# A change to a kernel

A Trainium2 kernel in raw Bass. Each change is traced through the code before it is run; then its result is given, and at the end why.

## The inputs

From the reference program:

~~~python
D_MODEL = 1024
BATCH = 1
SEQ = 2048
DEPTH = 1
CHUNK = 64
Q_BLOCK = 128
EPS = 1e-6
NEG_INF = -1e30
ATT_HEADS = 8
ATT_KV_HEADS = 2
ATT_HEAD_DIM = 64
ATT_Q_WIDTH = ATT_HEADS * ATT_HEAD_DIM
ATT_KV_WIDTH = ATT_KV_HEADS * ATT_HEAD_DIM
IDX_HEADS = 8
IDX_DIM = 32
TOPK_MAX = 256
ROPE_THETA = 500000.0
ROPE_FRACTION = 4
MLSTM_HEADS = 4
MLSTM_HEAD_DIM = 128
MLSTM_WIDTH = MLSTM_HEADS * MLSTM_HEAD_DIM
CONV_WIDTH = 4
N_GROUPS = 4
EXPERTS_PER_GROUP = 8
N_EXPERTS = N_GROUPS * EXPERTS_PER_GROUP
TOP_K_EXPERTS = 2
D_EXPERT = 512
MOE_BLOCK = 128
SPLIT_SIZES = (ATT_Q_WIDTH, ATT_KV_WIDTH, ATT_KV_WIDTH,
               IDX_HEADS * IDX_DIM, IDX_DIM, IDX_HEADS,
               MLSTM_WIDTH, MLSTM_WIDTH, MLSTM_WIDTH, MLSTM_WIDTH,
               MLSTM_HEADS, MLSTM_HEADS,
               D_MODEL, D_MODEL)
D_IN_PROJ = sum(SPLIT_SIZES)
kernel_name = 'hybrid_dsa_mlstm_hmoe_block'
~~~

The reference program's inputs, by name, type and shape:

~~~text
x: float32 [1, 2048, 1024]
positions: int32 [1, 2048]
g_norm_mix: float32 [1, 1024]
w_in: float32 [1, 1024, 5168]
g_q_att: float32 [1, 64]
g_k_att: float32 [1, 64]
w_conv_mlstm: float32 [1, 4, 1024]
b_conv_mlstm: float32 [1, 1024]
b_igate: float32 [1, 4]
b_fgate: float32 [1, 4]
g_norm_mlstm_out: float32 [1, 512]
w_proj_att: float32 [1, 512, 1024]
w_proj_mlstm: float32 [1, 512, 1024]
w_out: float32 [1, 1024, 1024]
g_norm_moe: float32 [1, 1024]
w_router_group: float32 [1, 1024, 4]
b_router_group: float32 [1, 4]
w_router_expert: float32 [1, 1024, 32]
b_router_expert: float32 [1, 32]
w_exp_gate: float32 [1, 32, 1024, 512]
w_exp_up: float32 [1, 32, 1024, 512]
w_exp_down: float32 [1, 32, 512, 1024]
~~~

## The kernel

This version passes the check below. Parts that the changes do not touch are left out, as marked.

~~~python
import math
from contextlib import ExitStack
import concourse.bass as bass
from concourse import mybir
import numpy as np
F32 = mybir.dt.float32
F32R = mybir.dt.float32r
BF16 = mybir.dt.bfloat16
I32 = mybir.dt.int32
U32 = mybir.dt.uint32
ALU = mybir.AluOpType
ACT = mybir.ActivationFunctionType
AX = mybir.AxisListType
P = 128
SEQ, DM = 2048, 1024
NT = SEQ // P
KT = DM // P
NCH = SEQ // 512
# ... lines 19 to 25 left out
MH, MD = 4, 128
NG, EG, DE = 4, 8, 512
NE = NG * EG
# ... lines 29 to 36 left out
NBLK = 63
SLOTS = NBLK * P
# ... lines 39 to 41 left out
class Steps:
    def __init__(self, eng, sem):
        self.eng, self.sem, self.done, self.at, self.k = eng, sem, 0, 0, 0
    def __call__(self, ins):
        ins.then_inc(self.sem, 1)
        self.k += 1
        self.eng.wait_ge(self.sem, self.at + (self.done + self.k))
    def body(self, at):
        self.at, self.k = at, 0
    def end(self, trips, per):
        assert self.k == per, (self.k, per)
        self.done, self.at, self.k = self.done + trips * per, 0, 0
class Prog:
# ... lines 55 to 57 left out
        self.kind = scratch_kind
    def sw_sem(self, name, primed=False):
        s = self.nc.alloc_semaphore(name)
        if primed:
            row = self.dram(name + "_row", (P, NT), I32)
            self.nc.gpsimd.dma_start(row, self.i["positions"]).then_inc(s, PRIMED)
            self.nc.gpsimd.wait_ge(s, PRIMED)
        return s
    def semaphores(self, c, prefix="", from_start=""):
        nc, held, first = self.nc, [], from_start.split()
        def release():
            nc.clear_and_free_semaphores(held)
            nc.all_engine_barrier()
        def sem(name):
            held.append(nc.alloc_semaphore(prefix + name))
            if name in first:
                nc.gpsimd.sem_inc(held[-1], START)
            return held[-1]
        c.callback(release)
        return sem
    def dram(self, name, shape, dt=F32):
        kw = {} if self.kind == "Internal" else {"kind": self.kind}
        self.d[name] = self.nc.dram_tensor(name, shape, dt, **kw).ap()
        return self.d[name]
def hold(eng, held):
    eng.sem_inc(held, 1)
# ... lines 84 to 86 left out
    nc.gpsimd.affine_select(out=tile, in_=tile, compare_op=ALU.not_equal, fill=1.0, base=0,
                            pattern=[[-1, P]], channel_multiplier=1).then_inc(sem, 1)
def rope_freqs():
# ... lines 90 to 96 stand in the diff
    ORDER = [4, 5, 6, 7, 0, 1, 2, 3]
    LASTM = NGRP * KT - 1
    with ExitStack() as c:
        sb = lambda n, s, d=F32: c.enter_context(nc.sbuf_tensor("o_" + n, s, d))
        sem = pg.semaphores(c, "o_")
        y_hi, y_lo = sb("y_hi", [P, 8, W], F32R), sb("y_lo", [P, 8, W], F32R)
        YR, REC = sb("y", [P, 4, W]), sb("inverse", [P, 4, W])
        PR = sb("p", [P, 2, 8, P])
        p_hi, p_lo = sb("p_hi", [P, 2, 8, P], F32R), sb("p_lo", [P, 2, 8, P], F32R)
        w_hi, w_lo = sb("w_hi", [P, KT, DM], F32R), sb("w_lo", [P, KT, DM], F32R)
        gt = sb("gate", [P, 2, 2, W])
        m_hi, m_lo = sb("m_hi", [P, KT, W], F32R), sb("m_lo", [P, KT, W], F32R)
        MR = sb("m", [P, 2, W])
        X, XN, XT, SQ = sb("x", [P, 2, DM]), sb("xn", [P, 2, DM]), sb("xT", [P, KT, P]), sb("sq", [P, DM], BF16)
# ... lines 111 to 120 left out
        g_in = [sem(f"gate_in{b}") for b in range(2)]
        w_in = [pg.sw_sem(f"o_w_in{k}") for k in range(2)]
        x_in = [sem(f"x_in{b}") for b in range(2)]
        st1 = [pg.sw_sem(f"x1_stored{b}") for b in range(2)]
        stn = [pg.sw_sem(f"xn_stored{b}") for b in range(2)]
        (consts, setup, sum_in, rec_ok, rec_st, rec_in, n_ok, yh, yl, ph, pl, wh, wl) = (sem(n) for n in (
# ... lines 127 to 132 left out
        def _(sp):
# ... lines 134 to 140 left out
            def gates(u):
# ... lines 142 to 144 left out
                sp.dma_start(gt[:, b, :, :], pg.d["projT"][C_GA:C_GA + 2 * DM, g * W:(g + 1) * W].rearrange("(z r) n -> r z n", z=2)[m * P:(m + 1) * P]
                             ).then_inc(g_in[b], 16)
# ... lines 147 to 162 left out
            def residual(t):
# ... lines 164 to 166 left out
                sp.dma_start(X[:, t % 2, :], i["x"][t * P:(t + 1) * P, :]).then_inc(x_in[t % 2], 16)
# ... lines 168 to 176 left out
            for g in range(NGRP):
                for m in range(KT):
# ... lines 179 to 182 left out
                    if u == 1:
                        sp.dma_start(G[:, :], i["g_norm_moe"].partition_broadcast(P)).then_inc(consts, 16)
                        sp.dma_start(WR[:, :, 0:NG], i["w_router_group"].rearrange("(k p) n -> p k n", p=P)).then_inc(consts, 16)
                        sp.dma_start(WR[:, :, NG:NR], i["w_router_expert"].rearrange("(k p) n -> p k n", p=P)).then_inc(consts, 16)
                        sp.dma_start(BI[:, 0, 0:NG], i["b_router_group"].partition_broadcast(P)).then_inc(consts, 16)
                        sp.dma_start(BI[:, 0, NG:NR], i["b_router_expert"].partition_broadcast(P)).then_inc(consts, 16)
# ... lines 189 to 285 left out
        def _(dve):
# ... lines 287 to 298 left out
            def rows(g, at):
                for x in at:
                    k = ORDER[x]
                    dve.wait_ge(yh, 8 * g + x + 1)
                    raw = REC[:, k, :] if k < 4 else YR[:, k - 4, :]
# ... lines 304 to 324 left out
            def logits(t):
                dve.wait_ge(lg_ps, t + 1)
                v.tensor_copy(LG[:, t, :], pr[:, 0:NR]).then_inc(lg_ok, 1)
            def output(t):
# ... lines 329 to 331 left out
                v.scalar_tensor_tensor(out=X[:, b, :], in0=po[:, :], scalar=0.5, in1=X[:, b, :], op0=ALU.mult, op1=ALU.add).then_inc(x1_ok, 1)
# ... lines 333 to 346 left out
            for g in range(NGRP):
                for m in range(KT):
# ... lines 349 to 353 left out
                    if g == 0:
                        dve.wait_ge(wh, m + 1)
                        v.tensor_tensor(w_lo[:, m, :], X[:, m % 2, :], w_hi[:, m, :].bitcast(F32), ALU.subtract).then_inc(wl, 1)
# ... lines 357 to 371 left out
        def _(pe):
# ... lines 373 to 419 left out
            pe.wait_ge(setup, 2)
# ... lines 421 to 427 left out
            transposes(NT - 1, 0)
            transposes(NT - 1, 1)
# ... lines 430 to 445 stand in the diff
        BE = sb("be", [1, LAST + 1], I32)
        IDN = sb("ident", [P, P])
        psX = c.enter_context(nc.psum_tensor("e_pX", [P, KT, P], F32))
# ... lines 449 to 457 stand in the diff
            nonlocal at
            size = math.prod(shape)
            at += size
            axes = " ".join("abcd"[:len(shape)])
            return room[:, at - size:at].rearrange(f"p ({axes}) -> p {axes}", **dict(zip("abcd", shape)))
        sel, OH, T2 = carve(NT, NG, EG), carve(2, NT, NE), carve(2, NT, NE)
        og, ge, pr4 = (carve(NT, NG) for _ in range(3))
        il, il2, o1, o2, pr8 = (carve(NT, EG) for _ in range(5))
# ... lines 466 to 476 stand in the diff
        hot = XG[:, 0, :].bitcast(BF16)[:, 0:2 * NT * NBLK].rearrange("p (s b) -> p s b", b=NBLK)
        w_in = [sem(f"w{u}") for u in range(NU)]
# ... lines 479 to 488 stand in the diff
                             "hh_ok", "hl_ok", "y_ps", "ya_ok", "yv_ok"))
        ix_ok = sem("ix_ok")
        x_in, y_st = pg.sw_sem("e_x_in"), pg.sw_sem("e_y_st", primed=True)
        block = c.enter_context(nc.Block())
        wg, wu, wd = i["w_exp_gate"], i["w_exp_up"], i["w_exp_down"]
        def blocks_in_use(eng):
            eng.wait_ge(be_ok, 1)
            return (eng.value_load(BE[0:1, USED:USED + 1], min_val=2 * NT, max_val=NBLK),
                    eng.value_load(BE[0:1, LAST:LAST + 1], min_val=2 * NT - 1, max_val=NBLK - 1))
        @block.sync
        def _(sp):
            def load_gate_up(e, cond, last=None):
                for u in range(KT):
                    if last is not None:
                        sp.wait_ge(gl, last * KT + (u + 1))
                        hold(sp, held)
                    sp.dma_start(raw[:, u, 0:DE], wg[bass.ds(e, 1), u * P:(u + 1) * P, :].rearrange("o p n -> (o p) n"), **cond).then_inc(w_in[u], 16)
                    sp.dma_start(raw[:, u, DE:2 * DE], wu[bass.ds(e, 1), u * P:(u + 1) * P, :].rearrange("o p n -> (o p) n"), **cond).then_inc(w_in[u], 16)
            def load_down(e, cond, last=None):
                for k in range(KH):
                    if last is not None:
                        sp.wait_ge(dl, last * KH + (k + 1))
                        hold(sp, held)
                    sp.dma_start(raw[:, KT + k, :], wd[bass.ds(e, 1), k * P:(k + 1) * P, :].rearrange("o p n -> (o p) n"), **cond).then_inc(w_in[KT + k], 16)
# ... lines 513 to 534 stand in the diff
            for k in range(KH):
                sp.wait_ge(w_in[KT + k], 16 * used)
                hold(sp, held)
        @block.gpsimd
        def _(pool):
            g = nc.gpsimd
            g.iota(w4i[:, 0, :], [[-1, NG]], base=NG, channel_multiplier=0)
# ... lines 542 to 544 left out
            g.iota(ci[:, :], [[1, P]], base=0, channel_multiplier=0).then_inc(r_set, 1)
# ... lines 546 to 551 left out
            identity(nc, pool, IDN[:, :], setup)
            pool.wait_ge(hot_ok, 1)
            g.tensor_tensor(in_blk[:, :, 1, :], hot, tf[:, :, :].broadcast_to([P, 2 * NT, NBLK]), ALU.mult).then_inc(blk_ok, 1)
            used, end = blocks_in_use(pool)
            def gather(n, b):
                pool.indirect_dma_start(XG[:, b, :], None, pg.d["xn"], bass.IndirectOffsetOnAxis(ix[:, b:b + 1].bitcast(U32), 0)).then_inc(x_in, 16)
            def indices(n, b):
# ... lines 559 to 605 stand in the diff
            pe.wait_ge(cnt_in, 1)
            nc.tensor.matmul(psY[:, 0:512], lt[:, :], OB[:, :, :].rearrange("p t e -> p (t e)"), start=True, stop=True)
            nc.tensor.matmul(psY[:, 512:1024], ones[:, :], OB[:, :, :].rearrange("p t e -> p (t e)"), start=True, stop=True).then_inc(cnt_ps, 1)
            pe.wait_ge(setup, 2)
            pe.wait_ge(ef_in, 1)
            nc.tensor.matmul(psH[0:1, 0, :], ef[:, :], IDN[:, :], start=True, stop=True).then_inc(ef_ps, 1)
            pe.wait_ge(blk_ok, 2)
# ... lines 613 to 618 left out
            used, end = blocks_in_use(pe)
# ... lines 620 to 625 left out
            def gate_up(n):
                pe.wait_ge(xl_ok, n + 1)
                pe.wait_ge(h_ok, n)
                for k in range(KT):
                    pe.wait_ge(gl, n * KT + (k + 1))
# ... lines 631 to 635 left out
            def hidden_t(n):
                pe.wait_ge(h_ok, n + 1)
# ... lines 638 to 640 left out
            def down(n):
# ... lines 642 to 644 left out
                for k in range(KH):
                    pe.wait_ge(dl, n * KH + (k + 1))
# ... lines 647 to 654 left out
            def next_block(n, b):
                hidden_t(n - 1)
                gate_up(n)
                rows_t(n + 1, b)
                down(n - 1)
            with pe.Fori(0, NBLK // 2) as t:
                n = 2 * t + 1
                with pe.If(n < used):
                    next_block(n, 0)
                    with pe.If(n + 1 < used):
                        next_block(n + 1, 1)
            hidden_t(end)
            down(end)
        @block.scalar
        def _(act):
# ... lines 670 to 672 left out
            nc.scalar.activation(xp[:, :, :], df[:, :, :], ACT.Exp).then_inc(ex_ok, 1)
            for u in range(EARLY):
# ... lines 675 to 681 stand in the diff
                act.wait_ge(gu_ps, n * KT)
                nc.scalar.copy(x_hi[:, :, :], psX[:, :, :]).then_inc(xh_ok, 1)
            def gate_up_weights(n, lo, hi, first=False):
                for u in range(lo, hi):
                    act.wait_ge(w_in[u], 32 * n + 32)
                    if not first:
                        act.wait_ge(gu_ps, (n - 1) * KT + (u + 1))
                    nc.scalar.copy(w_hi[:, u, :], raw[:, u, :]).then_inc(gh, 1)
            def gate(n):
                act.wait_ge(gu_ps, n * KT + KT)
                act.wait_ge(h_ok, n)
                nc.scalar.activation(SG[:, :], psG[:, 0, :], ACT.Silu).then_inc(sg_ok, 1)
            def down_operands(n):
# ... lines 695 to 697 left out
                for k in range(KH):
                    act.wait_ge(w_in[KT + k], 16 * n + 16)
                    nc.scalar.copy(w_hi[:, KT + k, :], raw[:, KT + k, :]).then_inc(dh, 1)
            def result(n):
                act.wait_ge(y_ps, n + 1 + START)
                act.wait_ge(y_st, 16 * n + PRIMED)
                nc.scalar.copy(Y[:, 0:512], psY[:, 0:512]).then_inc(ya_ok, 1)
# ... lines 705 to 711 left out
            def next_block(n):
                down_operands(n - 1)
                gate_up_weights(n + 1, 0, EARLY)
                gate(n)
                rows(n + 1)
                gate_up_weights(n + 1, EARLY, KT)
                result(n - 1)
            with act.Fori(0, NBLK // 2) as t:
                n = 2 * t + 1
                with act.If(n < used):
                    next_block(n)
                    with act.If(n + 1 < used):
# ... lines 724 to 734 stand in the diff
            v = nc.vector
            dve.wait_ge(r_set, 1)
            v.tensor_copy(w4[:, :, :], w4i[:, :, :])
# ... lines 738 to 744 stand in the diff
                n = x.shape[2]
                s(v.tensor_reduce(m[:, :, 0], x, AX.X, ALU.max))
                s(v.tensor_tensor(pri, x, m.broadcast_to([P, NT, n]), ALU.is_equal))
                s(v.tensor_tensor(pri, pri, w.broadcast_to([P, NT, n]), ALU.mult))
                s(v.tensor_reduce(mt[:, :, 0], pri, AX.X, ALU.max))
                s(v.tensor_tensor(hot, pri, mt[:, :, :].broadcast_to([P, NT, n]), ALU.is_equal))
            first_max(groups, gm[:, :, :], og, pr4, w4[:, :, :])
            v.tensor_tensor(ge, groups, gm[:, :, :].broadcast_to([P, NT, NG]), ALU.subtract).then_inc(ex_in, 1)
            s(v.tensor_tensor(sel, LG[:, :, NG:NR].rearrange("p t (g e) -> p t g e", e=EG),
# ... lines 754 to 783 left out
            v.tensor_scalar(le[:, :], be[:, :], pf[:, :], 0.0, ALU.is_le, ALU.add, accum_out=ef[:, :]).then_inc(ef_in, 1)
# ... lines 785 to 792 left out
            v.tensor_tensor(hot, BLf[:, :, :].broadcast_to([P, 2 * NT, NBLK]), cf[:, :, 0:NBLK].broadcast_to([P, 2 * NT, NBLK]), ALU.is_equal).then_inc(hot_ok, 1)
            s(v.scalar_tensor_tensor(out=ROWf[:, :, :], in0=BLf[:, :, :], scalar=-float(P), in1=SLf[:, :, :], op0=ALU.mult, op1=ALU.add))
            for k in range(2):
                part = slice(k * NT, (k + 1) * NT)
                v.tensor_tensor(in_row[:, part, :], ROWf[:, part, :].broadcast_to([P, NT, P]), cf[:, :, :].broadcast_to([P, NT, P]), ALU.is_equal
                                ).then_inc(row_ok, 1)
            dve.wait_ge(ef_ps, 1)
            v.tensor_scalar(BE[:, 0:NBLK], psH[0:1, 0, 0:NBLK], float(NE - 1), None, ALU.min)
# ... lines 801 to 811 stand in the diff
            used, end = blocks_in_use(dve)
            def rows(n):
                dve.wait_ge(xh_ok, n + 1)
                nc.vector.tensor_tensor(x_lo[:, :, :], psX[:, :, :], x_hi[:, :, :].bitcast(F32), ALU.subtract).then_inc(xl_ok, 1)
            def gate_up_weights(n, lo, hi):
# ... lines 817 to 826 stand in the diff
                for k in range(KH):
                    dve.wait_ge(dh, n * KH + (k + 1))
                    nc.vector.tensor_tensor(w_lo[:, KT + k, :], raw[:, KT + k, :], w_hi[:, KT + k, :].bitcast(F32), ALU.subtract).then_inc(dl, 1)
            def result(n):
                dve.wait_ge(y_ps, n + 1 + START)
                dve.wait_ge(y_st, 16 * n + PRIMED)
                nc.vector.tensor_copy(Y[:, 512:], psY[:, 512:]).then_inc(yv_ok, 1)
# ... lines 834 to 866 stand in the diff
    out["b_igate"] = np.repeat(out["b_igate"], NT).reshape(MH * NT, 1)
    out["b_fgate"] = np.repeat(out["b_fgate"], NT).reshape(MH * NT, 1)
    out["w_conv_mlstm"] = np.ascontiguousarray(out["w_conv_mlstm"].reshape(CONV, 2 * MH, P).transpose(2, 0, 1))
    out["b_conv_mlstm"] = np.ascontiguousarray(out["b_conv_mlstm"].reshape(2 * MH, P).T)
# ... lines 871 to 891 left out
        sem = pg.semaphores(c)
        w_v = i["w_in"].rearrange("(k p) n -> p k n", p=P)
        head_operands(pg, c, sem, h_hi, h_lo, w_v, w_raw, w_hi, w_lo)
def head_operands(pg, c, sem, h_hi, h_lo, w_v, w_raw, w_hi, w_lo):
    nc, i = pg.nc, pg.i
    sb = lambda n, s, d=F32: c.enter_context(nc.sbuf_tensor("a_" + n, s, d))
    TAB, CE = sb("tables", [P, 4, SEQ]), sb("expanded", [P, 2, 4, P])
    X, T1, T2, SQ = sb("x", [P, 3, 512]), sb("t1", [P, 2, 512]), sb("t2", [P, 512]), sb("sq", [P, 3, 512])
# ... lines 900 to 908 left out
    (loads, setup, sin_arg, sin_ok, ce_ok, wh_ok, wl_ok, unit_ok, x_ok, ev_ok, t1_ok, rot_ok, t2_ok, aux_ps, aux_ok, y_ok, hi_ok, lo_ok, own_v, own_p) = (
        sem("a_" + n) for n in ("loads", "setup", "sin_arg", "sin_ok", "expanded_ok", "w_hi_ok", "w_lo_ok", "unit_ok", "x_ok", "unit_out_ok", "t1_ok",
# ... lines 911 to 917 left out
    XT = 8
# ... lines 919 to 922 left out
    w_in, consts, ident_ok, eps_ok, table_ok = (sem(n) for n in ("w_in", "p1_consts", "p1_ident", "p1_eps", "p1_table"))
# ... lines 924 to 936 left out
    def _(sp):
        def load(m):
            tile = ORDER[m] if m < HEAD else m
            sp.wait_ge(wl_ok, m)
            sp.dma_start(w_raw[:, :, :], w_v[:, :, tile * P:(tile + 1) * P]).then_inc(w_in, 16)
        def store(u):
            tile, q = ORDER[u // NCH], u % NCH
            if u >= ROPED:
                sp.wait_ge(aux_ok, u + 9)
                sp.dma_start(pg.d["v"][:, 4 * q:4 * q + 4, :, :], T1[:, u % 2, :].rearrange("p (t v d) -> p t v d", v=AKV, d=AD)).then_inc(v_st[u % 2], 16)
                return
            sp.wait_ge(hi_ok, u + 1)
            sp.wait_ge(lo_ok, u + 1)
            for s, part in enumerate((HI, LO)):
                if u < IDX:
                    out = pg.d["iq_parts"][s, (tile - 6) * P:(tile - 5) * P, cols(q)]
                elif u < KEY:
                    out = pg.d["ik_parts"][s, :, cols(q)]
                elif tile == 4:
                    out = pg.d["k_parts"][s, :, cols(q)]
                else:
                    out = pg.d["q_parts"][s, tile * P:(tile + 1) * P, cols(q)]
                rows = ID if IDX <= u < KEY else P
                sp.dma_start(out, part[0:rows, u % 2, :].bitcast(F32)).then_inc(hl_st[u % 2], 16)
# ... lines 961 to 969 left out
        sp.dma_start(w_raw[:, :, :], w_v[:, :, ORDER[0] * P:(ORDER[0] + 1) * P]).then_inc(w_in, 16)
        for t in range(4, XT):
            tokens(t)
        sp.dma_start(pos_i[:, :], i["positions"]).then_inc(loads, 16)
        for b in range(2):
            sp.dma_start(gains[b * AD:(b + 1) * AD, 0:1], i["g_q_att"].rearrange("(d o) -> d o", o=1)).then_inc(loads, 16)
            sp.dma_start(gains[b * AD:(b + 1) * AD, 1:2], i["g_k_att"].rearrange("(d o) -> d o", o=1)).then_inc(loads, 16)
# ... lines 977 to 1178 left out
    def _(dve):
# ... lines 1180 to 1184 left out
        def expand(a):
# ... lines 1186 to 1191 left out
            to = CE[:, a % 2, :, :].rearrange("p t (h d) -> p t h d", d=d)
# ... lines 1193 to 1226 left out
        def turned(t):
            for h, ks in halves(t):
                dve.wait_ge(hi_done, h + 1)
                at = slice(t * P, (t + 1) * P)
                v.tensor_tensor(h_lo[:, ks, at], aux[:, h % 2, :].rearrange("p (k n) -> p k n", n=P), h_hi[:, ks, at].bitcast(F32), ALU.subtract).then_inc(lo_done, 1)
# ... lines 1232 to 1243 left out
        dve.wait_ge(loads, 16 * 5)
# ... lines 1245 to 1251 left out
        A, K, KH, KL = ang[:, :, :], kk[:, :, :], kh[:, :, :], kl[:, :, :]
# ... lines 1253 to 1308 left out
        return min(UNITS * KT, AT_ONCE + int(self.us / self.per))
def tail_and_index(pg, h_hi, h_lo, w_raw, w_hi, w_lo):
# ... lines 1311 to 1317 stand in the diff
        out_t = sb("out", [P, 2, 512])
# ... lines 1319 to 1330 stand in the diff
        mask_st = [pg.sw_sem(f"x_mask_stored{j}") for j in range(4)]
        z_ok, relu_ok, sum_ok, sg_ok, flip_ok, cand_ok, act_cnt, t_ok, back_ok, m_ok, mb_ok, own_s = (sem(n) for n in (
# ... lines 1333 to 1335 left out
        CUM = [S[:, j, 0:SEQ // 2].bitcast(mybir.dt.float16) for j in range(4)]
        SEL = [S[:, j, SEQ // 2:SEQ].bitcast(BF16) for j in range(4)]
        MB = [S[:, j, 0:SEQ // 2].bitcast(BF16) for j in range(4)]
        w_v = i["w_in"].rearrange("(k p) n -> p k n", p=P)
# ... lines 1340 to 1344 left out
        def _(sp):
            def load(m):
                at, w = cols(m)
                if m > READY:
                    sp.wait_ge(wl_ok, m - READY)
                sp.dma_start(w_raw[:, :, 0:w], w_v[:, :, at:at + w]).then_inc(w_in, 16)
            def store(u):
                at, w = cols(u // NCH)
                sp.wait_ge(ev_ok, u + 1)
                sp.dma_start(proj[at:at + w, (u % NCH) * 512:(u % NCH + 1) * 512], out_t[0:w, u % 2, :]).then_inc(stored[u % 2], 16)
            for k in range(4):
                sp.dma_start(IK[k * ID:(k + 1) * ID, :].bitcast(F32), pg.d["ik_parts"][k % 2]).then_inc(loads, 16)
            sp.dma_start(IW[:, :, :], pg.d["iw"]).then_inc(loads, 16)
            for m in range(TAIL):
                store(NCH * m)
                store(NCH * m + 1)
# ... lines 1361 to 1375 stand in the diff
                if x >= 2:
                    pool.wait_ge(z_ok, sum(IH * len(pieces(n)) for n in BLOCKS[:x - 1]))
# ... lines 1378 to 1381 left out
            def store(x, j):
                n = BLOCKS[x]
                pool.wait_ge(mb_ok, x + 1)
                pool.dma_start(mask_d[n][:, 0:width(n)], MB[j][:, 0:width(n)]).then_inc(mask_st[j], 16)
            load(0)
            load(1)
            nc.gpsimd.memset(neg[:, :], NEG)
            nc.gpsimd.memset(onei[:, :], 1)
            for z in (cnt, need, thr):
                nc.gpsimd.memset(z[:, :], 1.0 if z is thr else 0.0)
# ... lines 1392 to 1398 stand in the diff
                    if x + k + 2 < len(BLOCKS):
                        load(x + k + 2)
                for j, _ in quad:
                    store(x, j)
# ... lines 1403 to 1406 left out
        def _(pe):
# ... lines 1408 to 1441 left out
            pe.wait_ge(loads, 80)
# ... lines 1443 to 1464 left out
        def _(act):
            pace, state = Pace(), [0, 0]
            def weights(m):
                w = cols(m)[1]
                act.wait_ge(w_in, 16 * (m - READY) + 16)
                act.wait_ge(unit_ok, NCH * (m - 1))
                nc.scalar.copy(w_hi[:, m % 2, :, 0:w], w_raw[:, :, 0:w]).then_inc(wh_ok, 1)
            def out(u):
                w = cols(u // NCH)[1]
                act.wait_ge(unit_ok, u + 1)
                if u >= 2:
                    act.wait_ge(stored[u % 2], 16 * (u // 2))
# ... lines 1477 to 1492 left out
            act.wait_ge(setup, 1)
            k = x = f = b = e = 0
            for g, quad in enumerate(QUADS):
# ... lines 1496 to 1506 left out
                for j, n in mine:
                    nc.scalar.activation(S[:, j, 0:width(n)], S[:, j, 0:width(n)], ACT.Identity, scale=sg[:, j:j + 1]).then_inc(flip_ok, 1)
# ... lines 1509 to 1640 left out
def attend_and_recur(pg):
# ... lines 1642 to 1646 left out
    RW = MH * NT
# ... lines 1648 to 1655 left out
    at_nm, at_st, at = {0: 0}, {}, 1
# ... lines 1657 to 1680 left out
    with ExitStack() as c:
        sb = lambda n, s, d=F32: c.enter_context(nc.sbuf_tensor("t_" + n, s, d))
        sem = pg.semaphores(c, "t_")
# ... lines 1684 to 1687 left out
        X, MN, WI = sb("m_X", [P, 2, 4, MH, P]), sb("m_MN", [P, 2, MH, P]), sb("m_WI", [P, 2, MH, P])
# ... lines 1689 to 1703 left out
        gF, gI, ge, gl, gb, gd, gc, gM = (sb("g_" + n, [RW, P]) for n in ("F", "I", "e", "l", "b", "d", "cm", "M"))
# ... lines 1705 to 1713 left out
        SQ = T2
# ... lines 1715 to 1720 left out
        setup, idf_ok, idb_ok, row_ok = (sem(n) for n in ("setup", "idf_ok", "idb_ok", "row_ok"))
# ... lines 1722 to 1725 left out
        y_st = [sem(f"y_stored{b}") for b in range(2)]
# ... lines 1727 to 1730 left out
        g_in, c_in, taps = pg.sw_sem("t_g_in"), pg.sw_sem("t_u_in"), sem("u_taps_ok")
        u_in = [sem(f"u_in{b}") for b in range(3)]
        c_st = [sem(f"u_stored{b}") for b in range(3)]
        pad, y0_ok, tap_ok, th_ok, cy_ok = (sem("u_" + n) for n in ("pad", "y0_ok", "tap_ok", "th_ok", "out_ok"))
        x_in = [sem(f"m_x_in{b}") for b in range(2)]
        r_in = [sem(f"m_rows_in{b}") for b in range(2)]
        ym_st = [sem(f"m_stored{b}") for b in range(2)]
        (m_in, m_set, qw_ok, ar_ok, e_ok, s_ps, mp_ok, kw_ok, v_ps, vo_ok, n_ps, n1_ok, sq_ok, cs_ok, u_ps, cn_ok, t1_ok, h_ok, yt_ps, ym_ok) = (
            sem("m_" + n) for n in ("in", "set", "qw_ok", "ar_ok", "e_ok", "s_ps", "pt_ok", "kw_ok", "v_ps", "v_ok", "n_ps", "n1_ok", "sq_ok",
                                    "scaled_ok", "u_ps", "cn_ok", "t1_ok", "h_ok", "y_ps", "ym_ok"))
# ... lines 1741 to 1748 left out
        def _(sp):
# ... lines 1750 to 1767 left out
            def load_chunk(k):
                b, at = k % 2, slice(k * P, (k + 1) * P)
# ... lines 1770 to 1773 left out
            def load_convolved(k):
                b, at = k % 2, slice(k * P, (k + 1) * P)
# ... lines 1776 to 1859 left out
            def store(s):
                n, v = STEPS[s]
                sp.wait_ge(ou_ok, s + 1)
                for k in range(2):
                    sp.dma_start(y_d[k * AD:(k + 1) * AD, 2 * v:2 * v + 2, n * P:(n + 1) * P],
                                 OU[0:AD, s % 2, k::2, :]).then_inc(y_st[s % 2], 16)
                sp.dma_start(sum_d[v * R4:(v + 1) * R4, n * P:(n + 1) * P].rearrange("(o h) n -> o h n", o=1), OU[AD:AD + 1, s % 2, :, :]
                             ).then_inc(y_st[s % 2], 16)
# ... lines 1868 to 2222 left out
        def _(dve):
# ... lines 2224 to 2248 left out
            def side(f):
# ... lines 2250 to 2319 left out
                if k is not None:
# ... lines 2321 to 2323 left out
                    v_.scalar_tensor_tensor(out=KW[:, :, :], in0=B2[:, 1, :].rearrange("p (h n) -> p h n", n=P), scalar=KS_SCALE,
                                            in1=COL[:, 3, :, k:k + 1].broadcast_to([P, MH, P]), op0=ALU.mult, op1=ALU.mult).then_inc(kw_ok, 1)
                k = chunk_at(f, 8)
                if k is not None:
# ... lines 2328 to 2331 left out
                    v_.tensor_reduce(ss[:, :], SQ[:, :, :], AX.X, ALU.add).then_inc(ss_ok, 1)
                k = chunk_at(f, 10)
                if k is not None:
                    dve.wait_ge(sc_ok, k + 1)
                    if k:
                        dve.wait_ge(h_ok, k)
                    v_.tensor_tensor(T1[:, :, :], N1[:, :, 0:MD], sc[:, :].unsqueeze(2).broadcast_to([P, MH, MD]), ALU.mult).then_inc(t1_ok, 1)
# ... lines 2339 to 2366 left out
def build(nc, ins, out):
    pg = Prog(nc, ins)
    pg.out = out
# ... lines 2370 to 2378 left out
    with ExitStack() as c:
        LG, BI = c.enter_context(nc.sbuf_tensor("logits", [P, NT, NG + NE], F32)), c.enter_context(nc.sbuf_tensor("router_bias", [P, 1, NG + NE], F32))
# ... lines 2381 to 2383 left out
def kernel(**inputs):
    import concourse.bacc as bacc
    from concourse.bass_utils import run_bass_kernel_spmd
    nc = bacc.Bacc("TRN2", target_bir_lowering=False, num_devices=1, dynamic_dma_scratch_size=8192)
    arrays, ins = {}, {}
# ... lines 2389 to 2395 stand in the diff
~~~

## The check

Each version is built for the chip and then run in the instruction-level simulator with its race detector on. The run must end, and the outputs must be finite and agree with the reference within bounds. A version can fail by a data race, a semaphore race, a deadlock, NaN or inf, wrong values, a read of memory that it has not written, or a refusal by the build. The simulator fills memory that was never written with NaN and refuses most reads of bytes that still belong to an earlier tile. The race detector takes semaphore waits and drains, with what follows from them, as order. Queue order serves between TensorE's matmuls and transposes, except in the row-tile case below; on another engine it does not order a compute instruction's write after an earlier compute instruction's read, whatever the distance. It also counts as data races, when nothing orders them, two engines on one PSUM bank and 32-partition quadrant, reads included; two matmuls from different row tiles of one tiling mode into one bank and quadrant; and two Pool instructions in which different Q7 cores both read or both write the same 16 partitions, the cores being counted from each operand's start partition. A wait on an engine's compute instruction covers its earlier compute instructions. Most reads of SBUF or PSUM bytes last written under another tensor's name are refused, padding included.

## Change 1, to the kernel above

~~~diff
--- before.py
+++ after.py
@@ -90,7 +90,7 @@
     return [float(np.float32(np.float64(ROPE_THETA) ** (-2.0 * j / 16))) for j in range(8)]
 def merge_and_output(pg, LG, BI):
     nc, i = pg.nc, pg.i
-    x1_d, xn_d = pg.dram("x1", (SEQ, DM)), pg.dram("xn", (SEQ, DM))
+    x1_d, xn_d = pg.out, pg.dram("xn", (SEQ, DM))
     rec_d = pg.d["inverse_sums"]
     NR, W, NGRP = NG + NE, 512, SEQ // 512
     TILES = W // P
@@ -430,16 +430,19 @@
             router(NT - 1)
 def route_and_experts(pg, LG, BI):
     nc, i = pg.nc, pg.i
-    yb_d = pg.d["slot_out"]
-    NR, KH, XBUF, YBUF = NG + NE, DE // P, 8, 6
+    gate_d = pg.dram("gates_of_tokens", (SEQ, 4))
+    NR, KH, ROOM = NG + NE, DE // P, 6
     NU = KT + KH
     with ExitStack() as c:
         sb = lambda n, s, d=F32: c.enter_context(nc.sbuf_tensor("e_" + n, s, d))
         sem = pg.semaphores(c, "e_", "y_ps ya_ok yv_ok")
         raw = sb("raw", [P, NU, 1024])
         w_hi, w_lo = sb("w_hi", [P, NU, 1024], F32R), sb("w_lo", [P, NU, 1024], F32R)
-        XG, Y, work = sb("xg", [P, 2, DM]), sb("y", [P, DM]), sb("work", [P, XBUF, DM])
+        XG, Y, work = sb("xg", [P, 2, DM]), sb("y", [P, DM]), sb("work", [P, ROOM, DM])
         IX, IXF, ix = sb("ix", [P, NBLK + 2], I32), sb("ix_f", [P, NBLK]), sb("ix_now", [P, 2], I32)
+        TO, TOF, to, pad = sb("to", [P, NBLK], I32), sb("to_f", [P, NBLK]), sb("to_now", [P, 3], I32), sb("pad", [P, 1])
+        T4, GR = sb("gate_table", [P, NT, 4]), sb("gate_rows", [P, 2, 4])
+        HIT, GT, SLOT = sb("hit", [P, 2, 2]), sb("gate_now", [P, 2, 1]), sb("slot_now", [P, 2, 1])
         x_hi, x_lo = sb("x_hi", [P, KT, P], F32R), sb("x_lo", [P, KT, P], F32R)
         SG, H = sb("sg", [P, DE]), sb("h", [P, DE])
         h_hi, h_lo = sb("h_hi", [P, KH, P], F32R), sb("h_lo", [P, KH, P], F32R)
@@ -449,9 +452,7 @@
         psG = c.enter_context(nc.psum_tensor("e_pG", [P, 2, DE], F32))
         psH = c.enter_context(nc.psum_tensor("e_pH", [P, KH, P], F32))
         psY = c.enter_context(nc.psum_tensor("e_pY", [P, DM], F32))
-        SL, GA = sb("slots", [P, 2, NT], I32), sb("gates", [P, 2, NT])
-        X = [work[:, t, :] for t in range(XBUF)] + [raw[:, u, :] for u in range(KT)]
-        YG = [raw[:, KT + k, :] for k in range(KH)] + [XG[:, b, :] for b in range(2)]
+        GA = sb("gates", [P, 2, NT])
         room = work[:, :, :].rearrange("p a b -> p (a b)")
         at = 0
         def carve(*shape):
@@ -466,11 +467,12 @@
         rank, tot, cum = carve(NT, NE), carve(NT, NE), carve(NT + 1, NE)
         OB, lt, ones = (carve(n // 2).bitcast(BF16) for n in (NT * NE, P, P))
         OB = OB.rearrange("p (t e) -> p t e", e=NE)
-        assert at <= XBUF * DM
+        assert at <= ROOM * DM
         gm, gs, m1, m2, mt, df, xp, dn = (sb(n, [P, NT, 1]) for n in ("gm", "gs", "m1", "m2", "mt", "df", "exp_df", "dn"))
         nb, be, bs, le, ef = sb("nb", [P, NE]), sb("blocks_end", [P, NE]), sb("bs", [P, 1, NE]), sb("le", [P, NE]), sb("ef", [P, 1])
         SLf, BLf, ROWf = (sb(n, [P, 2 * NT, 1]) for n in ("slf", "blf", "rowf"))
         w4i, w8i, ti, pi, ci = sb("w4i", [P, 1, NG], I32), sb("w8i", [P, 1, EG], I32), sb("ti", [P, 2, NT], I32), sb("pi", [P, 1], I32), sb("ci", [P, P], I32)
+        pf1 = sb("pf1", [P, 1])
         w4, w8, tf, pf, cf = sb("w4", [P, 1, NG]), sb("w8", [P, 1, EG]), sb("tf", [P, 2 * NT, 1]), sb("pf", [P, 1]), sb("cf", [P, 1, P])
         in_row = raw[:, KT:KT + 2, :].rearrange("p a b -> p (a b)").bitcast(BF16).rearrange("p (s r) -> p s r", r=P)
         in_blk = raw[:, KT + 2:KT + 4, :].rearrange("p a b -> p (a b)").bitcast(BF16)[:, 0:2 * NT * 2 * NBLK].rearrange("p (s z b) -> p s z b", z=2, b=NBLK)
@@ -479,10 +481,8 @@
         held = sem("held")
         (r_set, own, ex_in, ex_ok, cnt_in, cnt_ps, ef_in, ef_ps, be_ok, hot_ok, blk_ok, row_ok, tab_ps, tab_ok) = (sem("r_" + n) for n in (
             "set", "own", "ex_in", "ex_ok", "cnt_in", "cnt_ps", "ef_in", "ef_ps", "be_ok", "hot_ok", "blk_ok", "row_ok", "tab_ps", "tab_ok"))
-        g_in = [pg.sw_sem(f"rows_gathered{b}") for b in range(YBUF)]
-        r_in = [sem(f"residual_in{t}") for t in range(NT)]
-        o_st = [sem(f"stored{b}") for b in range(2)]
-        c_first, c_ok = sem("first_added"), sem("both_added")
+        t4_ok, t4_st, to_set, to_ok, hit_ok, gate_ok, slot_ok = (sem(n) for n in ("table_ok", "table_stored", "to_set", "to_ok", "hit_ok", "gate_ok", "slot_ok"))
+        gr_in = pg.sw_sem("e_gate_rows_in")
         EARLY = KT - 2
         (setup, gh, gl, dh, dl, xt_ps, xh_ok, xl_ok, gu_ps, sg_ok, h_ok, ht_ps, hh_ok, hl_ok, y_ps, ya_ok, yv_ok) = (
             sem(n) for n in ("setup", "gate_up_hi", "gate_up_lo", "down_hi", "down_lo", "xt_ps", "xh_ok", "xl_ok", "gu_ps", "sg_ok", "h_ok", "ht_ps",
@@ -513,22 +513,18 @@
             def expert(n):
                 return sp.value_load(BE[0:1, bass.ds(n, 1)], min_val=0, max_val=NE - 1)
             load_gate_up(0, {})
+            sp.wait_ge(t4_ok, 1)
+            sp.dma_start(gate_d.rearrange("(t p) c -> p t c", p=P), T4[:, :, :]).then_inc(t4_st, 16)
             used, end = blocks_in_use(sp)
             e1 = expert(1)
             sp.wait_ge(tab_ok, 1)
             load_down(0, {})
             load_gate_up(e1, dict(cond=e1 != 0), 0)
-            for t in range(XBUF):
-                sp.dma_start(X[t], pg.d["x1"][t * P:(t + 1) * P, :]).then_inc(r_in[t], 16)
             with sp.Fori(1, NBLK) as n:
                 with sp.If(n < used):
                     before, this, after = expert(n - 1), expert(n), expert(n + 1)
                     load_gate_up(after, dict(cond=after != this), n)
                     load_down(this, dict(cond=this != before), n - 1)
-            sp.wait_ge(gl, KT * used + KT)
-            hold(sp, held)
-            for t in range(XBUF, NT):
-                sp.dma_start(X[t], pg.d["x1"][t * P:(t + 1) * P, :]).then_inc(r_in[t], 16)
             for u in range(KT):
                 sp.wait_ge(w_in[u], 32 * used + 32)
                 hold(sp, held)
@@ -559,47 +555,75 @@
                 nc.gpsimd.tensor_copy(ix[:, b:b + 1], IX[:, bass.ds(n, 1)]).then_inc(ix_ok, 1)
                 pool.wait_ge(ix_ok, n + 1)
                 hold(pool, held)
-            def store(n):
+            def gate_rows(b):
+                pool.indirect_dma_start(GR[:, b, :], None, gate_d, bass.IndirectOffsetOnAxis(ix[:, b:b + 1].bitcast(U32), 0)).then_inc(gr_in, 16)
+            def gate(n, b):
+                pool.wait_ge(gr_in, 16 * n + 16)
+                hold(pool, held)
+                g.tensor_scalar(HIT[:, b, :], GR[:, b, 0:2], SLOT[:, b, :], None, ALU.is_equal).then_inc(hit_ok, 1)
+                pool.wait_ge(hit_ok, 2 * n + 1)
+                hold(pool, held)
+                g.tensor_tensor(HIT[:, b, :], HIT[:, b, :], GR[:, b, 2:4], ALU.mult).then_inc(hit_ok, 1)
+                g.tensor_scalar(SLOT[:, b, :], SLOT[:, b, :], float(2 * P), None, ALU.add).then_inc(slot_ok, 1)
+                pool.wait_ge(hit_ok, 2 * n + 2)
+                hold(pool, held)
+                g.tensor_tensor(GT[:, b, :], HIT[:, b, 0:1], HIT[:, b, 1:2], ALU.add).then_inc(gate_ok, 1)
+                pool.wait_ge(slot_ok, n + 1)
+                hold(pool, held)
+            def targets(n, b):
+                g.tensor_copy(to[:, b:b + 1], TO[:, bass.ds(n, 1)]).then_inc(to_ok, 1)
+            def add_rows(n, b):
+                pool.wait_ge(to_ok, n + 1)
+                hold(pool, held)
                 pool.wait_ge(ya_ok, n + 1 + START)
                 pool.wait_ge(yv_ok, n + 1 + START)
-                pool.dma_start(yb_d[bass.ds(n * P, P), :], Y[:, :]).then_inc(y_st, 16)
+                hold(pool, held)
+                pool.indirect_dma_start(pg.out, bass.IndirectOffsetOnAxis(to[:, b:b + 1].bitcast(U32), 0), Y[:, :], None, compute_op=ALU.add).then_inc(y_st, 16)
             pool.wait_ge(tab_ok, 1)
             indices(0, 0)
             gather(0, 0)
             indices(1, 1)
+            pool.wait_ge(t4_st, 16)
+            gate_rows(0)
             pool.wait_ge(x_in, 16)
             gather(1, 1)
+            gate_rows(1)
+            pool.wait_ge(to_set, 1)
+            targets(0, 0)
+            gate(0, 0)
             pool.wait_ge(x_in, 32)
             pool.wait_ge(xt_ps, 1)
             indices(2, 0)
             gather(2, 0)
+            gate_rows(0)
             def next_rows(n, b):
                 pool.wait_ge(x_in, 16 * n + 32)
                 pool.wait_ge(xt_ps, n + 1)
+                gate(n, 1 - b)
                 indices(n + 2, 1 - b)
                 gather(n + 2, 1 - b)
-                store(n - 1)
+                gate_rows(1 - b)
+                add_rows(n - 1, b)
+                targets(n, 1 - b)
             with pool.Fori(0, NBLK // 2) as t:
                 n = 2 * t + 1
                 with pool.If(n < used):
                     next_rows(n, 0)
                     with pool.If(n + 1 < used):
                         next_rows(n + 1, 1)
-            store(end)
+            g.tensor_copy(to[:, 2:3], TO[:, bass.ds(end, 1)]).then_inc(to_ok, 1)
+            pool.wait_ge(to_ok, used + 1)
+            hold(pool, held)
+            add_rows(end, 2)
             pool.wait_ge(x_in, 16 * used + 32)
+            pool.wait_ge(gr_in, 16 * used + 32)
+            hold(pool, held)
             pool.wait_ge(y_st, 16 * used + PRIMED)
             hold(pool, held)
             pool.wait_ge(dl, KH * used)
             hold(pool, held)
             pool.wait_ge(xt_ps, used + 1)
             hold(pool, held)
-            for t in range(NT):
-                for k in range(2):
-                    q = 2 * t + k
-                    if q >= YBUF:
-                        pool.wait_ge(c_ok if k else c_first, t - YBUF // 2 + 1)
-                    pool.indirect_dma_start(YG[q % YBUF], None, yb_d, bass.IndirectOffsetOnAxis(SL[:, k, t:t + 1].bitcast(U32), 0)
-                                            ).then_inc(g_in[q % YBUF], 16)
         @block.tensor
         def _(pe):
             pe.wait_ge(r_set, 3)
@@ -675,7 +699,7 @@
                 act.wait_ge(w_in[u], 32)
                 nc.scalar.copy(w_hi[:, u, :], raw[:, u, :]).then_inc(gh, 1)
             act.wait_ge(hot_ok, 1)
-            nc.scalar.activation(in_blk[:, :, 0, :], hot, ACT.Identity, scale=pf[:, :]).then_inc(blk_ok, 1)
+            nc.scalar.activation(in_blk[:, :, 0, :], hot, ACT.Identity, scale=pf1[:, :]).then_inc(blk_ok, 1)
             used, end = blocks_in_use(act)
             def rows(n):
                 act.wait_ge(xt_ps, n + 1)
@@ -724,11 +748,6 @@
                         next_block(n + 1)
             down_operands(end)
             result(end)
-            for t in range(NT):
-                act.wait_ge(c_ok, t + 1)
-                act.dma_start(pg.out[t * P:(t + 1) * P, :], X[t]).then_inc(o_st[t % 2], 16)
-            for b in range(2):
-                act.wait_ge(o_st[b], 16 * (NT // 2))
         @block.vector
         def _(dve):
             s = Steps(dve, own)
@@ -738,7 +757,11 @@
             v.tensor_copy(w8[:, :, :], w8i[:, :, :])
             v.tensor_copy(tf[:, :, 0], ti[:, :, :].rearrange("p k t -> p (k t)"))
             v.tensor_copy(pf[:, :], pi[:, :])
-            v.tensor_copy(cf[:, 0, :], ci[:, :])
+            s(v.tensor_copy(cf[:, 0, :], ci[:, :]))
+            v.tensor_scalar(pf1[:, :], pf[:, :], 1.0, None, ALU.add)
+            v.tensor_scalar(pad[:, :], pf[:, :], float(SEQ + 1), None, ALU.add)
+            v.tensor_copy(SLOT[:, 0, :], pf[:, :])
+            v.tensor_scalar(SLOT[:, 1, :], pf[:, :], float(P), None, ALU.add)
             s(v.tensor_tensor(LG[:, :, :], LG[:, :, :], BI[:, :, :].broadcast_to([P, NT, NR]), ALU.add))
             groups = LG[:, :, 0:NG]
             def first_max(x, m, hot, pri, w):
@@ -801,11 +824,14 @@
             v.memset(BE[:, NBLK:USED], NE - 1)
             v.tensor_copy(BE[:, USED:USED + 1], be[0:1, NE - 1:NE])
             v.tensor_scalar(BE[:, LAST:LAST + 1], be[0:1, NE - 1:NE], -1.0, None, ALU.add).then_inc(be_ok, 1)
-            v.tensor_copy(SL[:, :, :].rearrange("p k t -> p (k t)"), SLf[:, :, 0])
+            v.tensor_copy(T4[:, :, 0:2], SLf[:, :, 0].rearrange("p (k t) -> p t k", k=2))
+            v.tensor_copy(T4[:, :, 2:4], GA[:, :, :].rearrange("p k t -> p t k")).then_inc(t4_ok, 1)
             dve.wait_ge(tab_ps, 1)
             s(v.tensor_copy(IXF[:, :], psG[:, 0, 0:NBLK]))
             s(v.scalar_tensor_tensor(out=IXF[:, :], in0=psG[:, 0, NBLK:2 * NBLK], scalar=float(P), in1=IXF[:, :], op0=ALU.mult, op1=ALU.add))
-            v.tensor_copy(IX[:, 0:NBLK], IXF[:, :]).then_inc(tab_ok, 1)
+            v.tensor_scalar(IX[:, 0:NBLK], IXF[:, :], -1.0, 0.0, ALU.add, ALU.max).then_inc(tab_ok, 1)
+            s(v.tensor_scalar(TOF[:, :], IXF[:, :], 0.0, pad[:, :], ALU.is_equal, ALU.mult))
+            v.scalar_tensor_tensor(out=TO[:, :], in0=TOF[:, :], scalar=-1.0, in1=IXF[:, :], op0=ALU.add, op1=ALU.add).then_inc(to_set, 1)
             for u in range(EARLY):
                 dve.wait_ge(gh, u + 1)
                 v.tensor_tensor(w_lo[:, u, :], raw[:, u, :], w_hi[:, u, :].bitcast(F32), ALU.subtract).then_inc(gl, 1)
@@ -817,10 +843,11 @@
                 for u in range(lo, hi):
                     dve.wait_ge(gh, n * KT + (u + 1))
                     nc.vector.tensor_tensor(w_lo[:, u, :], raw[:, u, :], w_hi[:, u, :].bitcast(F32), ALU.subtract).then_inc(gl, 1)
-            def hidden(n):
+            def hidden(n, b):
                 dve.wait_ge(sg_ok, n + 1)
                 dve.wait_ge(ht_ps, n)
-                nc.vector.tensor_tensor(H[:, :], psG[:, 1, :], SG[:, :], ALU.mult).then_inc(h_ok, 1)
+                dve.wait_ge(gate_ok, n + 1)
+                nc.vector.scalar_tensor_tensor(out=H[:, :], in0=psG[:, 1, :], scalar=GT[:, b, :], in1=SG[:, :], op0=ALU.mult, op1=ALU.mult).then_inc(h_ok, 1)
             def down_operands(n):
                 dve.wait_ge(hh_ok, n + 1)
                 nc.vector.tensor_tensor(h_lo[:, :, :], psH[:, :, :], h_hi[:, :, :].bitcast(F32), ALU.subtract).then_inc(hl_ok, 1)
@@ -834,33 +861,24 @@
             rows(0)
             gate_up_weights(0, EARLY, KT)
             gate_up_weights(1, 0, EARLY)
-            hidden(0)
+            hidden(0, 0)
             rows(1)
             gate_up_weights(1, EARLY, KT)
-            def next_block(n):
+            def next_block(n, b):
                 down_operands(n - 1)
                 gate_up_weights(n + 1, 0, EARLY)
-                hidden(n)
+                hidden(n, b)
                 rows(n + 1)
                 gate_up_weights(n + 1, EARLY, KT)
                 result(n - 1)
             with dve.Fori(0, NBLK // 2) as t:
                 n = 2 * t + 1
                 with dve.If(n < used):
-                    next_block(n)
+                    next_block(n, 1)
                     with dve.If(n + 1 < used):
-                        next_block(n + 1)
+                        next_block(n + 1, 0)
             down_operands(end)
             result(end)
-            for t in range(NT):
-                dve.wait_ge(r_in[t], 16)
-                for k in range(2):
-                    q = 2 * t + k
-                    if k:
-                        dve.wait_ge(c_first, t + 1)
-                    dve.wait_ge(g_in[q % YBUF], 16 * (q // YBUF + 1))
-                    nc.vector.scalar_tensor_tensor(out=X[t], in0=YG[q % YBUF], scalar=GA[:, k, t:t + 1], in1=X[t],
-                                                   op0=ALU.mult, op1=ALU.add).then_inc(c_ok if k else c_first, 1)
 def layout(a):
     out = {n: np.ascontiguousarray(v[0]) for n, v in a.items()}
     out["positions"] = np.ascontiguousarray(out["positions"].reshape(NT, P).T)
@@ -1311,7 +1329,6 @@
     nc, i = pg.nc, pg.i
     proj = pg.d["projT"]
     mask_d = pg.dram("mask", (NT, P, SEQ), BF16)
-    yb_d = pg.dram("slot_out", (SLOTS, DM))
     with ExitStack() as c:
         sb = lambda n, s, d=F32: c.enter_context(nc.sbuf_tensor("x_" + n, s, d))
         sem = pg.semaphores(c, "x_")
@@ -1319,12 +1336,12 @@
         IK, IQ, IW = sb("ik", [P, SEQ], F32R), sb("iq", [P, 2, IH, P], F32R), sb("iw", [P, NT, IH])
         S, R, G = sb("score", [P, 4, SEQ]), sb("relu", [P, 2, 1024]), sb("above", [P, SEQ], BF16)
         BIT, BITF, onei = sb("bits", [P, 33], I32), sb("bits_f", [P, 32]), sb("one_i", [P, 4], I32)
-        neg, Z = sb("neg", [P, 1]), sb("zeros", [P, 1, DM // 4])
+        neg = sb("neg", [P, 1])
         cnt, pos, sg, need, thr, miss, t, ties = (sb(n, [P, 4]) for n in ("count", "is_pos", "sign", "need", "count_thr", "miss", "kth", "ties"))
         cand, drop, nxt = (sb(n, [P, 4], I32) for n in ("cand", "drop", "next_up"))
         ps = c.enter_context(nc.psum_tensor("x_ps", [P, 4, 512], F32))
         zp = c.enter_context(nc.psum_tensor("x_z", [P, 2, 1024], F32))
-        w_in, loads, setup, z_set, z_st = (sem(n) for n in ("w_in", "loads", "setup", "zeros_set", "zeros_stored"))
+        w_in, loads, setup = (sem(n) for n in ("w_in", "loads", "setup"))
         wh_ok, wl_ok, unit_ok, ev_ok = (sem(n) for n in ("w_hi_ok", "w_lo_ok", "unit_ok", "unit_out_ok"))
         iq_in = [sem(f"iq_in{b}") for b in range(2)]
         stored = [sem(f"unit_stored{b}") for b in range(2)]
@@ -1361,15 +1378,9 @@
                 if m + 2 < TAIL:
                     load(m + 2)
                 store(NCH * m + 2)
-                if m == 0:
-                    sp.wait_ge(z_set, 1)
-                for n in range(2 * NT + 2 * m, min(2 * NT + 2 * m + 2, NBLK)):
-                    sp.dma_start(yb_d[n * P:(n + 1) * P, :].rearrange("p (r n) -> p r n", r=4), Z[:, :, :].broadcast_to([P, 4, DM // 4])
-                                 ).then_inc(z_st, 16)
                 store(NCH * m + 3)
             for b in range(2):
                 sp.wait_ge(stored[b], 16 * (UNITS // 2))
-            sp.wait_ge(z_st, 16 * (NBLK - 2 * NT))
         @block.gpsimd
         def _(pool):
             def load(x):
@@ -1392,7 +1403,6 @@
             for n in range(31):
                 nc.gpsimd.memset(BIT[:, n:n + 1], 1 << (30 - n))
             nc.gpsimd.memset(BIT[:, 31:33], 0).then_inc(setup, 1)
-            nc.gpsimd.memset(Z[:, :, :], 0.0).then_inc(z_set, 1)
             x = 0
             for g, quad in enumerate(QUADS):
                 for k in range(len(quad)):
@@ -2389,7 +2399,7 @@
     for name, a in layout({n: np.asarray(v) for n, v in inputs.items()}).items():
         arrays["in_" + name] = a
         ins[name] = nc.dram_tensor("in_" + name, a.shape, mybir.dt.from_np(a.dtype), kind="ExternalInput").ap()
-    out = nc.dram_tensor("out_0_dram", (SEQ, DM), F32, kind="ExternalOutput").ap()
+    out = nc.dram_tensor("out_0_dram", (SEQ + P, DM), F32, kind="ExternalOutput").ap()
     build(nc, ins, out)
     r = run_bass_kernel_spmd(nc, [arrays], core_ids=[0])
-    return r.results[0]["out_0_dram"].reshape(1, SEQ, DM)
+    return r.results[0]["out_0_dram"][:SEQ].reshape(1, SEQ, DM)
~~~

### Trace

1. Diff, in order.
   - `x1_d` becomes `pg.out`, so x1 is stored straight into rows 0..2047.
   - `slot_out` goes; `gates_of_tokens` (2048×4) comes. `work` shrinks from 8 to 6 rows of DM.
   - New SBUF: `TO, TOF, to, pad, T4, GR, HIT, GT, SLOT, pf1`. `SL, X, YG` go.
   - New semaphores: `t4_ok, t4_st, to_set, to_ok, hit_ok, gate_ok, slot_ok, gr_in`. `g_in, r_in, o_st, c_first, c_ok` go.
   - SP stores T4; its residual loads go.
   - Pool gathers gate rows, computes gates and scatter-adds Y; the final gathers go.
   - ACT scales by `pf1`; its final stores go. DVE makes IX, TO and T4, and `hidden` takes GT; its final combine goes.
   - The zero fill of `slot_out` goes. The output gets SEQ+128 rows.

2. Space. The carve is 512+1024+1024 = 2560, +192, +640, +512+512+544 = 4960, +256+64+64 = 5344 words, under 6·1024 = 6144. The assertion holds. `work` returns 8 KiB per partition and the new tiles take about 1 KiB, so no growth.

3. Indices. `pf1` = p+1, at most 128, which bf16 holds exactly. IXF is p+1+128t for a filled slot and 0 for a pad. IX = max(IXF-1, 0). For a pad, TOF = 1·(p+SEQ+1), and TO = TOF-1+IXF = SEQ+p. For a filled slot TOF = 0 and TO is the token. Pads in one block land in 128 distinct rows, and one expert's block cannot name a token twice, so each scatter has unique indices, as the Trainium skill's DMA page demands. `s(v.tensor_copy(cf...))` drains `pf` before it is read on DVE.

4. Gate arithmetic. SLOT[:,b] starts at p or 128+p and grows by 256, so block n row p meets 128n+p. T4 columns 0:2 are slots and 2:4 gates. A pad reads token 0's row, matches neither slot, and gets gate 0, hence H = 0 and Y = 0. Scaling H before the down projection is equal to scaling after it. How GA is ordered before T4's second copy lies in left-out lines.

5. Scatter order. Could add n overlap add n-1 on a token? `add_rows(n)` waits `ya_ok, n + 1 + START`, and ACT's copy waits `act.wait_ge(y_st, 16 * n + PRIMED)`, i.e. add n-1 complete. The adds are serial. The new DRAM adds after the x1 stores rely on the unseen end of the previous phase (its waits are left out).

6. Column reuse of `to`. Trip n=1: add_rows(0,0) uses column 0, targets(1,1) writes column 1. Trip n=2: add_rows(1,1), whose ya_ok wait implies add 0 complete, then targets(2,0). The last block is copied to column 2; targets ran for blocks 0..used-1, so the count is used, then used+1, matching `pool.wait_ge(to_ok, used + 1)`.

7. HIT, GT and SLOT on Pool. HIT's in-place multiply waits `hit_ok, 2 * n + 1`; the add waits 2n+2; the SLOT write follows the wait on its reader. GT[:,b] for n is rewritten only after xt_ps n+1; PE reached rows_t(n) after hidden_t(n-2), which waits h_ok n-1, so hidden(n-2) has read it and gate_ok for n-2 was seen. HIT reuse is closed by the same chain. DVE waits `gate_ok, n + 1`. Parity: hidden(0,0), next_block(1,1), next_block(2,0) agree with Pool's gate(1,1), gate(2,0).

8. The table store. SP waits `t4_ok, 1`, stores, and Pool waits `t4_st, 16` before the first gate gather. DVE's T4 copies precede `dve.wait_ge(tab_ps, 1)`, and nothing there depends on SP's later loads, so no cycle is seen.

9. `gr_in`, one semaphore for all gate gathers. Prologue on Pool: gather(0,0); indices(1,1); wait t4_st; `gate_rows(0)` (+16); `pool.wait_ge(x_in, 16)`; gather(1,1); `gate_rows(1)` (+16); wait to_set; then gate(0,0) runs `pool.wait_ge(gr_in, 16 * n + 16)` with n=0, so it waits for 16. Is anything between the two issues a wait on the first? `x_in` ≥ 16 covers only gather(0,0), which was issued before gate_rows(0). `to_set` is a DVE event. So at the wait for 16, 32 increments may be outstanding from two DMAs.

10. Does order on the Pool queue settle it? The DMA page of the Trainium skill says a DMA's 16 increments come from engines that finish independently, and that with two in flight on one semaphore a wait for the first multiple can pass on the later one's early completions. Eight engines that have done both transfers give 16 while eight have not done the first. Strong ordering is within one engine only. GR[:,0] could then be read before all of it has landed.

11. The existing gathers on `x_in` differ: gather(1,1) is issued after the wait for 16, gather(2,0) after 32, and in the loop `16 * n + 32` counts every gather issued so far. Only one is ever outstanding. For `gr_in`, trip n=1 begins with blocks 0, 1 and 2 issued (48), and gate(1,1) waits for 32. The preceding `x_in` wait for 48 covers gather(2,0), issued after gate_rows(1), and with sixteen engine completions this might imply that block 1's gate rows landed by strong ordering. In the prologue no such wait stands before gate(0,0): `pool.wait_ge(x_in, 32)` comes after it. The first wait is therefore open. The final `16 * used + 32` is a full count and is sound.

12. Padding rows of the output. Only rows 0..2047 are seen to be stored; rows 2048..2175 have no visible writer. The add with `compute_op=ALU.add` reads its destination, so a pad slot reads an unwritten row. NaN + 0 would remain NaN there, and `[:SEQ]` drops it from the result. Whether an output tensor starts filled is not shown, so a refusal there is possible. It would come with the first add that holds a pad, which follows gate(0,0), since Y needs GT through H.

13. Weighing. Arithmetic, space, slot reuse and serial adds hold as far as printed. Two places remain: the `gr_in` wait for 16 with two gathers in flight, always reached and first in time, and the unwritten padding rows, met later and dependent on how the output begins. The forecast is a semaphore race on `gr_in` at gate(0,0); the main doubt is whether the detector takes Pool-queue DMAs as completing in order.

Verdict before the run: it fails with a semaphore race (chance of passing: 23 in 100).

### Result

The version failed with a semaphore race.

~~~text
SemaphoreRace: Pool (I-25268) waits for semaphore $144 e_gate_rows_in >= 16, which can be met by Pool (I-25257) (incremented it to 16) and also by Pool (I-25264) (incremented it to 32): on hardware the wait may pass after either.
~~~

## Trying a fix

Steps 9 and 10 found this fault. The message's `e_gate_rows_in` is `gr_in`: the wait for 16 is in gate(0,0), I-25257 is block 0's gather and I-25264 block 1's. Step 11's loop wait is the same line, so the change makes both wait for all issued gathers.

~~~diff
--- before.py
+++ after.py
@@ -559,5 +559,5 @@
                 pool.indirect_dma_start(GR[:, b, :], None, gate_d, bass.IndirectOffsetOnAxis(ix[:, b:b + 1].bitcast(U32), 0)).then_inc(gr_in, 16)
             def gate(n, b):
-                pool.wait_ge(gr_in, 16 * n + 16)
+                pool.wait_ge(gr_in, 16 * n + 32)
                 hold(pool, held)
                 g.tensor_scalar(HIT[:, b, :], GR[:, b, 0:2], SLOT[:, b, :], None, ALU.is_equal).then_inc(hit_ok, 1)
~~~

At gate(n, b) the gathers of blocks 0 to n+1 are issued, so 16 * n + 32 is their full count: 32 in the prologue, 48 at n = 1. Later increments follow the wait. No deadlock arises, since both gathers precede it, and the last wait still matches used + 2 gathers. The remaining risk is the one in step 12: accumulating into output rows 2048 and up, which no printed line writes. Chance of passing: 62 in 100.

The patched version passed the check.

The run confirms that a wait for the full count clears the message; it was not run on a chip. The patch cures the fault: when `gate` waits, every gate-row gather issued so far is counted. It gives up the overlap of block n's gate arithmetic with block n+1's gate-row gather. A semaphore for each column of `GR` would keep that overlap. The failing run named the prologue's wait and did not test the loop's separately.

## Why change 1 failed

The deciding rule is on the Trainium skill's DMA page: a DMA's 16 increments come from engines that finish independently, so two DMAs in flight on one semaphore can mix their counts. Before the change, the final gathers used `g_in`, one semaphore per buffer, and a buffer was gathered into again only after a wait on `c_ok` or `c_first`.

A chip could be harmed: eight engines done with both gathers already give 16, and `GR[:, 0, :]` could be read stale. The page reports such stale partitions on trn2; this kernel was not run there.

The trace in hindsight. Steps 9 and 10 decided it. Step 11 rightly set the `x_in` pattern, one gather outstanding, against `gr_in`. The result settles the doubt at the end of step 13: the checker does not take Pool-queue gathers as completing in order. Steps 4 and 5 leaned on left-out lines for GA and the x1 stores; the patched version keeps both unchanged, so the check accepts them. Step 12's unwritten padding rows are also in the patched version, and the check did not refuse the adds there; what those rows hold on a chip is not run.

To carry over. When several DMAs increment one semaphore, list at each wait every DMA that may already be issued. Each one that the wait does not count must be ordered after the wait, or after the increments that the wait counts; a wait for the full count leaves none of them uncounted. A wait for another gather that was issued before the counted one, such as `pool.wait_ge(x_in, 16)` here, does not give that order.
